# A change to a kernel

A Trainium2 kernel in raw Bass. Each change is traced through the code before it is run; then its result is given, and at the end why.

## The inputs

From the reference program:

~~~python
D_MODEL = 1024
BATCH = 1
SEQ = 256
DEPTH = 2
N_HEADS = 8
N_KV_HEADS = 2
HEAD_DIM = 64
GQA_GROUP = N_HEADS // N_KV_HEADS
WINDOW = 128
ATTN_BLOCK = WINDOW
Q_DIM = N_HEADS * HEAD_DIM
KV_DIM = N_KV_HEADS * HEAD_DIM
N_BUCKETS = 32
MAX_DISTANCE = 128
POOL_WINDOWS = (2, 4, 8, 16)
POOL_GROUPS = 4
POOL_GROUP_DIM = 128
POOL_DIM = POOL_GROUPS * POOL_GROUP_DIM
GMLP_CHUNK = 128
GMLP_GROUPS = 4
GMLP_DIM = 512
GMLP_GROUP_DIM = GMLP_DIM // GMLP_GROUPS
N_BRANCHES = 3
GATE_DIM = N_BRANCHES * D_MODEL
SPLIT_POINTS = (Q_DIM, Q_DIM + KV_DIM, Q_DIM + 2 * KV_DIM, Q_DIM + 2 * KV_DIM + POOL_DIM, Q_DIM + 2 * KV_DIM + POOL_DIM + GMLP_DIM, Q_DIM + 2 * KV_DIM + POOL_DIM + 2 * GMLP_DIM)
IN_DIM = Q_DIM + 2 * KV_DIM + POOL_DIM + 2 * GMLP_DIM + GATE_DIM
PEER_HEADS = 8
N_KEYS = 128
N_EXPERTS = N_KEYS * N_KEYS
PEER_TOPK = 16
PEER_QDIM = 256
PEER_HALF = PEER_QDIM // 2
PEER_BLOCK = 128
EPS = 1e-6
NEG_INF = -1e30
kernel_name = "hybrid_gated_swa_pool_gmlp_peer"
def setup_inputs(seed: int = 0) -> dict:
    key = jax.random.key(seed)
    ks = jax.random.split(key, 24)
    f32 = jnp.float32
    L, D = DEPTH, D_MODEL
    def nrm(k, shape, scale):
        return jax.random.normal(k, shape, f32) * scale
    return {
        "x": nrm(ks[0], (BATCH, SEQ, D), 1.0),
        "rel_bias": nrm(ks[1], (N_BUCKETS, N_HEADS), 0.5),
        "final_gain": 1.0 + nrm(ks[2], (D,), 0.02),
        "attn_norm_gain": 1.0 + nrm(ks[3], (L, D), 0.02),
        "w_in": nrm(ks[4], (L, D, IN_DIM), D ** -0.5),
        "b_gate": nrm(ks[5], (L, GATE_DIM), 0.02),
        "attn_sinks": nrm(ks[6], (L, N_HEADS), 0.5),
        "w_pool": nrm(ks[7], (L, POOL_GROUPS, POOL_GROUP_DIM, POOL_GROUP_DIM), POOL_GROUP_DIM ** -0.5),
        "pool_scale": 1.0 + nrm(ks[8], (L, POOL_DIM), 0.02),
        "gmlp_v_gain": 1.0 + nrm(ks[9], (L, GMLP_DIM), 0.02),
        "w_spatial": nrm(ks[10], (L, GMLP_GROUPS, GMLP_CHUNK, GMLP_CHUNK), GMLP_CHUNK ** -0.5),
        "b_spatial": 1.0 + nrm(ks[11], (L, GMLP_GROUPS, GMLP_CHUNK), 0.02),
        "w_branch_a": nrm(ks[12], (L, Q_DIM, D), Q_DIM ** -0.5),
        "w_branch_b": nrm(ks[13], (L, POOL_DIM, D), POOL_DIM ** -0.5),
        "w_branch_c": nrm(ks[14], (L, GMLP_DIM, D), GMLP_DIM ** -0.5),
        "w_out": nrm(ks[15], (L, D, D), D ** -0.5),
        "ffn_norm_gain": 1.0 + nrm(ks[16], (L, D), 0.02),
        "peer_w_query": nrm(ks[17], (L, D, PEER_HEADS * PEER_QDIM), D ** -0.5),
        "peer_sub_keys1": nrm(ks[18], (L, N_KEYS, PEER_HALF), PEER_HALF ** -0.5),
        "peer_sub_keys2": nrm(ks[19], (L, N_KEYS, PEER_HALF), PEER_HALF ** -0.5),
        "peer_expert_u": nrm(ks[20], (L, N_EXPERTS, D), D ** -0.5),
        "peer_expert_v": nrm(ks[21], (L, N_EXPERTS, D), PEER_HEADS ** -0.5),
    }
def setup_inputs(seed=0):
    import zlib
    import numpy as np
    out = dict(_drawn_inputs(seed))
    spreads = {}
    factors = {'final_gain': 2.777,
     'b_gate': 2.976,
     'attn_sinks': 4.851,
     'gmlp_v_gain': 3.179,
     'b_spatial': 2.674}
    for name, (base, spread) in spreads.items():
        noise = np.random.default_rng([zlib.crc32(name.encode()), seed]).standard_normal(out[name].shape)
        drawn = base * np.exp(spread * noise) if base else spread * noise
        out[name] = __import__('jax').numpy.asarray(drawn.astype(out[name].dtype))
    for name, factor in factors.items():
        out[name] = (out[name] * factor).astype(out[name].dtype)
    return out
~~~

## The kernel

This version passes the check below. Parts that the changes do not touch are left out, as marked.

~~~python
from contextlib import ExitStack
import numpy as np
import concourse.bass as bass
from concourse import mybir
F32 = mybir.dt.float32
F32R = mybir.dt.float32r
U32 = mybir.dt.uint32
ALU = mybir.AluOpType
ACT = mybir.ActivationFunctionType
AX = mybir.AxisListType
P = 128
D = 1024
KD = D // P
S = 256
TT = S // P
DEPTH = 2
HEADS, HD = 8, 64
QC = HEADS * HD // P
WINDOW = 128
BUCKETS, MAX_DIST = 32, 128
GROUPS = 4
POOL_WINDOWS = (2, 4, 8, 16)
PAD = 16
BR = 3
PH, TOPK, NK = 8, 16, 128
HALF_N = 512
EPS = 1e-6
NEG = -1e30
LOW = -3e38
TILE = 1024
RING = 4
STEPS = 4
BODY = 32
T_PARAM = 0
T_Q = T_PARAM + 2
T_K = T_Q + QC
T_V = T_K + 1
T_PZ = T_V + 1
T_GU = T_PZ + GROUPS
T_GV = T_GU + GROUPS
T_MIX = T_GV + 4
MIX_HALF = BR * 6
T_WO = T_MIX + 2 * MIX_HALF
T_WQ = T_WO + 8
T_PU = T_WQ + 2 * PH
PARKED = 40
HELD = 16
EARLY = PARKED + HELD
T_HU = T_PU + PARKED
T_PV = T_HU + HELD
T_HV = T_PV + PARKED
T_MU = T_HV + HELD
NT = T_PU + 2 * NK
assert T_PU % RING == 0 and PARKED % RING == 0 and NK % RING == 0 and RING == 4
MAIN = NK - EARLY
PER = BODY // KD
HIS = NT - 2 - HELD
LOP = T_PV + MAIN
TERMS = ((0, 0), (0, 1), (1, 0))
C_SK = 0
C_WPOOL = C_SK + 2 * NK
C_WSP = C_WPOOL + GROUPS * P
C_AGAIN = C_WSP + GROUPS * P
C_FGAIN = C_AGAIN + KD
C_BGATE = C_FGAIN + KD
C_PSCALE = C_BGATE + BR * KD
C_VGAIN = C_PSCALE + GROUPS
C_SINK = C_VGAIN + GROUPS
C_BSP = C_SINK + HEADS
C_END = C_BSP + GROUPS * P
assert C_END <= 2 * TILE
K_ID = 0
K_IOTA = K_ID + P
K_CINV = K_IOTA + P
K_TRIL = K_CINV + GROUPS * S
K_OH = K_TRIL + P
NDIST = 2 * P + P - 1
K_END = K_OH + NDIST
PLAN = (
# ... lines 80 to 85 left out
NG = len(PLAN)
NBANK = 8
NGV = sum(who == "V" for _, who in PLAN)
NGA = NG - NGV
NCHAIN = 59
NSCAL = 14
def taken_before(group):
    return (sum(who == "V" for _, who in PLAN[:group]), sum(who == "A" for _, who in PLAN[:group]))
def bank_of(group):
    late = first("h2T")
    return group % NBANK if group < late else 4 + (group - late) % 4
def last_in_bank(group):
    if group >= first("h2T"):
        return group - 4 if group - 4 >= first("h2T") else None
    return group - NBANK if group >= NBANK else None
def first(name):
    return [n for n, _ in PLAN].index(name)
def program(nc, x_in, stream, consts_in, rel_in, fgain_in, out):
    ctx = ExitStack()
    with ctx:
        def sb(name, shape, dt=F32):
            return ctx.enter_context(nc.sbuf_tensor(name, shape, dt))
        def sem(name):
            return ctx.enter_context(nc.semaphore(name))
# ... lines 110 to 122 left out
        used = [0]
        def part(*shape, dt=F32, at=None):
            n = int(np.prod(shape))
            a = used[0] if at is None else at
            if at is None:
                used[0] += n
            v = area[:, a:a + n]
            if dt != F32:
                v = v.bitcast(dt)
            if len(shape) == 1:
                return v
            names = [f"a{i}" for i in range(len(shape))]
            return v.rearrange(f"p ({' '.join(names)}) -> p {' '.join(names)}", **dict(zip(names[1:], shape[1:])))
        def halves_part(name, *shape):
            a = used[0]
            used[0] = a + 2 * int(np.prod(shape))
            return nc.alloc_sbuf_tensor_at(name, [P, 2, *shape], F32R, offset=area_base + 4 * a)
        gates_t = area[:, :].rearrange("p (e t) -> p e t", t=S)
# ... lines 141 to 191 left out
        onehot1 = x_row[:, 3 * S:7 * S].rearrange("p (s u k) -> p s u k", s=STEPS, u=2)
        onehot2 = nc.alloc_sbuf_tensor_at("onehot2", [P, STEPS, 2, NK], F32, offset=coef_base)
        bank = [ctx.enter_context(nc.psum_tensor(f"bank{i}", [P, HALF_N], F32)) for i in range(NBANK)]
# ... lines 195 to 201 left out
        scratch = nc.dram_tensor("rel_scratch", (HEADS, P, NDIST), F32).ap()
        held = nc.dram_tensor("held_blocks", (EARLY, P, S), F32).ap()
        ident = ids[:, K_ID:K_ID + P]
        iota = ids[:, K_IOTA:K_IOTA + P]
# ... lines 206 to 245 left out
        square_done = sem("square_done")
        onehot_ready = sem("onehot_ready")
        onehots_ready = sem("onehots_ready")
        outer_done = sem("outer_done")
        table_ready = sem("table_ready")
        act_done = sem("act_done")
        hi_pool = sem("hi_pool")
        held_stored = [sem(f"held_stored{i}") for i in range(2)]
        held_loaded = [sem(f"held_loaded{i}") for i in range(2)]
        product_ready = sem("product_ready")
        coef_hi = sem("coef_hi")
# ... lines 257 to 261 left out
        NQ = S // 2
        NG4 = S // 4
        block = ctx.enter_context(nc.Block())
        @block.sync
        def _(sp):
            sp.dma_start(x[:, :, :], x_in.rearrange("b (t p) d -> p (b t) d", p=P)).then_inc(x_loaded, 16)
# ... lines 268 to 270 left out
            def load(n, s, l):
                sp.dma_start(ring[:, s, :], stream[bass.ds(l * NT + n, 1)].rearrange("a p c -> (a p) c"))\
                    .then_inc(loaded[s], 16)
            for k in range(2):
                sp.sem_inc(held_stored[k], 16)
            with sp.Fori(0, DEPTH) as l:
                sp.wait_ge(lo_pool, l * LOP + 1)
# ... lines 278 to 285 left out
                sp.wait_ge(rel_written, 16)
                sp.dma_start(bias, bass.AP(scratch.tensor, P - 1, [[NDIST - 1, P], [P * NDIST, HEADS], [1, 2 * P]]))\
                    .then_inc(bias_loaded, 16)
                with sp.Fori(2, T_PU // RING + 1) as r:
                    for s in range(RING):
                        sp.wait_ge(lo_pool, l * LOP + r * RING + (s - RING + 2))
                        load(r * RING + s, s, l)
                def store(b, k):
                    sp.wait_ge(act_done, l * NK + b + 1)
                    sp.dma_start(held[bass.ds(b, 1)].rearrange("a p t -> (a p) t"), act[:, k, :])\
                        .then_inc(held_stored[k], 16)
                def load_behind(r, s):
                    sp.wait_ge(lo_pool, l * LOP + r * RING + (T_PU + s + 2))
                    load(r * RING + (T_PU + RING + s), s, l)
                for s in range(RING):
                    load_behind(0, s)
                    if s >= 2:
                        store(s - 2, s % 2)
                with sp.Fori(1, EARLY // RING) as r:
                    for s in range(RING):
                        load_behind(r, s)
                        store(r * RING + (s - 2), s % 2)
                for k in range(2):
                    store(EARLY - 2 + k, k)
                for k in range(2):
                    sp.wait_ge(held_stored[k], l * (8 * EARLY) + 16 * (EARLY // 2 + 1))
                def reload(b, k):
                    sp.dma_start(act[:, k, :], held[bass.ds(b, 1)].rearrange("a p t -> (a p) t")).then_inc(held_loaded[k], 16)
                for k in range(2):
                    reload(k, k)
                def load_v(r, s, more):
                    sp.wait_ge(lo_vector, l * NK + r * RING + (s + 2))
                    load(r * RING + (T_PV + RING + s), s, l)
                    if more:
                        sp.wait_ge(coef_ready, l * NK + r * RING + (s + 1))
                        reload(r * RING + (s + 2), s % 2)
                with sp.Fori(0, EARLY // RING - 1) as r:
                    for s in range(RING):
                        load_v(r, s, True)
                for s in range(RING):
                    load_v(EARLY // RING - 1, s, s < 2)
                for s in range(RING):
                    if s in (0, 1, 3):
                        sp.wait_ge(lo_pool, l * LOP + (T_PV + 1 + (1, 2, 0, 3)[s]))
                    else:
                        sp.wait_ge(lo_vector, l * NK + (EARLY + 2))
                    load(T_MU + RING + s, s, l)
                with sp.Fori(2, 2 * MAIN // RING) as r:
                    for s in range(RING):
                        if s % 2:
                            sp.wait_ge(lo_pool, l * LOP + r * 2 + (T_PV + 1 + (s - 1) // 2))
                        else:
                            sp.wait_ge(lo_vector, l * NK + r * 2 + (EARLY - 1 + s // 2))
                        load(r * RING + (T_MU + s), s, l)
            sp.wait_ge(x_ready, 4 * DEPTH + 4)
            sp.dma_start(ring[:, 0, :], fgain_in).then_inc(fgain_loaded, 16)
# ... lines 342 to 344 left out
            sp.wait_ge(out_written, 16 * TT)
        @block.gpsimd
        def _(pool):
            pool.memset(relx[BUCKETS:BUCKETS + 1, :], NEG).then_inc(rel_low, 1)
            pool.wait_ge(rel_low, 1)
            pool.sem_inc(lo_pool, 1)
            pool.wait_ge(rel_vector, 1)
            pool.wait_ge(loaded[RING - 1], 16)
            pool.dma_start(scratch, relv.unsqueeze(1).to_broadcast([HEADS, P, NDIST])).then_inc(rel_written, 16)
            pool.wait_ge(consts_loaded, 16)
            def subtract(s):
                pool.tensor_tensor(halves[:, s, 1, :], ring[:, s, :], halves[:, s, 0, :].bitcast(F32), ALU.subtract)\
                    .then_inc(lo_pool, 1)
            def low(n, s, l, before=0):
                pool.wait_ge(hi_done, l * HIS + n - (before + 1))
                subtract(s)
            with pool.Fori(0, DEPTH) as l:
                pool.wait_ge(params_ready, l + 1)
                pool.sem_inc(lo_pool, 2)
                low(2, 2, l)
                low(3, 3, l)
# ... lines 366 to 368 left out
                i.then_inc(wsp_ready, 1)
                with pool.Fori(1, T_HU // RING) as r:
                    for s in range(RING):
                        low(r * RING + s, s, l)
                with pool.Fori(0, HELD // RING) as r:
                    for s in range(RING):
                        n = r * RING + (T_HU + s)
# ... lines 376 to 380 left out
                        subtract(s)
                low(T_MU, 0, l, HELD)
                with pool.Fori(0, (MAIN - 1) // 2) as r:
                    low(r * 4 + (T_MU + 1), 1, l, HELD)
                    low(r * 4 + (T_MU + 3), 3, l, HELD)
                low(NT - 3, 1, l, HELD)
        @block.scalar
        def _(a):
            eps = stat[:, 15:16]
            one = stat[:, 12:13]
            def roots(base, wait):
                def squares(i):
                    wait(i)
                    hf, t = divmod(i, TT)
                    h = slice(hf * HALF_N, (hf + 1) * HALF_N)
                    a.activation(hn[:, t, h], x[:, t, h], ACT.Square, accum_out=stat[:, 6 * hf + t:6 * hf + t + 1])\
                        .then_inc(scal, 1)
                a.activation(stat[:, 13:14], one, ACT.Sqrt)
                for i in range(3):
                    squares(i)
                a.wait_ge(scal, base + 3)
                a.activation(stat[:, 0:2], stat[:, 0:2], ACT.Identity, bias=eps, scale=1.0 / D).then_inc(scal, 1)
                squares(3)
                a.wait_ge(scal, base + 5)
                for t in range(TT):
                    i = a.activation(stat[:, 2 + t:3 + t], stat[:, 6 + t:7 + t], ACT.Sqrt, bias=stat[:, t:t + 1],
                                     scale=1.0 / D)
                i.then_inc(root_ready, 1)
            a.wait_ge(chain, 1)
            with a.Fori(0, DEPTH) as l:
                g = [0]
                next_tile = [2]
                def high(n, s):
                    a.wait_ge(loaded[s], l * (16 * NT // RING) + (n - s) * (16 // RING) + 16)
                    a.activation(halves[:, s, 0, :], ring[:, s, :], ACT.Copy).then_inc(hi_done, 1)
                def high_up_to(last):
                    while next_tile[0] <= last:
                        n = next_tile[0]
                        if n >= RING:
                            a.wait_ge(tiles_used, l * NT + (n - RING + 1))
                        high(n, n % RING)
                        next_tile[0] += 1
                def group(name):
                    while PLAN[g[0]][1] != "A":
                        g[0] += 1
                    assert PLAN[g[0]][0] == name, (PLAN[g[0]], name)
                    a.wait_ge(groups_done, l * NG + (g[0] + 1))
                    g[0] += 1
                    return bank[bank_of(g[0] - 1)]
                def high_rows(name):
                    for c in range(4):
                        n, t = divmod(c, TT)
                        a.wait_ge(taken_v, l * NGV + taken_before(first(name) + c + 1)[0])
                        a.activation(hT[:, 0, 4 * n:4 * n + 4, t * P:(t + 1) * P], turned[:, c], ACT.Copy)\
                            .then_inc(hi_rows, 1)
# ... lines 436 to 439 left out
                a.wait_ge(scal, l * NSCAL + 7)
                a.sem_inc(params_ready, 1)
                high_up_to(RING - 1)
                high_rows("h1T")
# ... lines 444 to 478 left out
                for t in range(TT):
                    a.activation(attnT[:, 2 * t:2 * t + 2, :], gv[:, t, :].rearrange("p (c t) -> p c t", c=2), ACT.Square, accum_out=stat[:, 6 + t:7 + t])\
                        .then_inc(scal, 1)
                a.wait_ge(scal, l * NSCAL + 9)
# ... lines 483 to 503 left out
                for h in range(PH):
                    high_up_to(T_WQ + 2 * h + 1 + 3)
                    b = group("qq")
                    a.activation(qqT[:, h], b[:, :].rearrange("p (c t) -> p c t", c=2), ACT.Copy).then_inc(taken_a, 1)
                for n in range(8):
                    b = group("score")
                    a.activation(row[:, n // 4, 2 * (n % 4):2 * (n % 4) + 2].rearrange("p h c k -> p (h c k)"),
                                 b[:, :], ACT.Copy).then_inc(taken_a, 1)
                def gelu(k):
                    a.activation(act[:, k, :], bank_u[k][:, 0:S], ACT.Gelu_apprx_tanh).then_inc(act_done, 1)
                def park(r, s):
                    a.wait_ge(tiles_used, l * NT + r * RING + (T_PU + s + 1))
                    a.wait_ge(held_stored[s % 2], l * (8 * EARLY) + r * (8 * RING) + 16 * (s // 2 + 1))
                    gelu(s % 2)
                high_up_to(T_PU + RING - 1)
                a.activation(stat[:, 13:14], one, ACT.Gelu_apprx_tanh)
                with a.Fori(0, PARKED // RING - 1) as r:
                    for s in range(RING):
                        a.wait_ge(tiles_used, l * NT + r * RING + (T_PU + s + 1))
                        high(r * RING + (T_PU + RING + s), s)
                        park(r, s)
                a.wait_ge(shifted_ready, l + 1)
                a.activation(sel[:, 2], sel[:, 2], ACT.Exp).then_inc(gexp_ready, 1)
                for s in range(RING):
                    if s == RING - 1:
                        for t in range(TT):
                            b = group("sel")
                            a.activation(selT[:, :, t * P:(t + 1) * P], b[:, 0:3 * P].rearrange("p (c t) -> p c t", c=3),
                                         ACT.Copy).then_inc(taken_a, 1)
                    park(PARKED // RING - 1, s)
                a.wait_ge(taken_a, l * NGA + NGA)
                with a.Fori(0, NQ // BODY) as j:
                    def square(q):
                        a.wait_ge(outer_done, l * NQ + j * BODY + (q + 1))
                        a.activation(onehot1[:, q % STEPS, 1, :], iota, ACT.Square,
                                     bias=selT[:, 0, bass.ds(j * (2 * BODY) + (2 * q + 1), 1)], scale=-1.0)\
                            .then_inc(square_done, 1)
                    def onehot(q):
                        a.wait_ge(square_done, l * NQ + j * BODY + (q + 1))
                        rows = onehot1[:, q % STEPS, 1, :]
                        a.activation(rows, rows, ACT.Relu, bias=one, scale=-4.0).then_inc(onehot_ready, 1)
                    def table(g4):
                        a.wait_ge(outer_done, l * NQ + j * BODY + (STEPS + 2 * (g4 + 1)))
                        a.activation(gates_t[:, :, bass.ds(j * (2 * BODY) + 4 * g4, 4)],
                                     bank_g[g4 % 2][:, :].rearrange("p (t e) -> p e t", t=4), ACT.Copy)\
                            .then_inc(table_ready, 1)
                    def hold(i):
                        a.wait_ge(tiles_used, l * NT + j * PER + (T_HU + i + 1))
                        a.wait_ge(held_stored[i % 2], l * (8 * EARLY) + j * (8 * PER) + (8 * PARKED + 16 * (i // 2 + 1)))
                        gelu(i % 2)
                    for q in range(BODY):
                        if q % 2 == 0 and q >= 4:
                            table(q // 2 - 2)
                        square(q)
                        if q >= 1:
                            onehot(q - 1)
                        if q % KD == 3 and q > KD:
                            hold(q // KD - 1)
                    onehot(BODY - 1)
                    table(BODY // 2 - 2)
                    table(BODY // 2 - 1)
                    hold(PER - 1)
                for s in range(RING):
                    a.wait_ge(tiles_used, l * NT + (T_PV - RING + s + 1))
                    high(T_PV + s, s)
                with a.Fori(0, EARLY // RING) as r:
                    for s in range(RING):
                        a.wait_ge(tiles_used, l * NT + r * RING + (T_PV + s + 1))
                        high(r * RING + (T_PV + RING + s), s)
                def main(p, s, block=None, last=False):
                    a.wait_ge(tiles_used, l * NT + p + (T_MU + 1))
                    if not last:
                        high(p + (T_MU + RING), s)
                    if block is not None:
                        k = 1 if s == 1 else 0
                        a.wait_ge(coef_ready, l * NK + block - 1)
                        gelu(k)
                main(0, 0, EARLY)
                with a.Fori(0, MAIN // 2 - 2) as r:
                    main(r * 4 + 1, 1, r * 2 + (EARLY + 1))
                    main(r * 4 + 2, 2)
# ... lines 585 to 589 left out
                main(end + 2, 3, NK - 2)
                main(end + 4, 1, NK - 1, last=True)
            roots(NSCAL * DEPTH, lambda i: a.wait_ge(x_ready, 4 * DEPTH + (i + 1)))
        @block.vector
        def _(v):
            v.memset(stat[:, 12:13], 1.0)
            v.memset(stat[:, 15:16], EPS).then_inc(chain, 1)
            v.sem_inc(lo_vector, 1)
            v.wait_ge(x_loaded, 16)
            v.sem_inc(x_ready, 4)
            v.wait_ge(rel_product, 1)
            v.tensor_copy(relv, bank[0][0:HEADS, 0:NDIST]).then_inc(rel_vector, 1)
            with v.Fori(0, DEPTH) as l:
                links = [1]
                def link(ins):
                    links[0] += 1
                    ins.then_inc(chain, 1)
                    v.wait_ge(chain, l * NCHAIN + links[0])
                g = [0]
                def group(name):
                    while PLAN[g[0]][1] != "V":
                        g[0] += 1
                    assert PLAN[g[0]][0] == name, (PLAN[g[0]], name)
                    v.wait_ge(groups_done, l * NG + (g[0] + 1))
                    g[0] += 1
                    return bank[bank_of(g[0] - 1)]
                def halve(halves, full):
                    link(v.tensor_copy(halves[0], full))
                    return v.tensor_tensor(halves[1], full, halves[0].bitcast(F32), ALU.subtract)
                def transposed(name, col):
                    for n in range(2):
# ... lines 621 to 626 left out
                        for t in range(TT):
                            v.wait_ge(hi_rows, l * 8 + (0 if name == "h1T" else 4) + 2 * n + t + 1)
                            hi, lo = (hT[:, c, 4 * n:4 * n + 4, t * P:(t + 1) * P] for c in range(2))
                            i = v.tensor_tensor(lo, turned[:, 2 * n + t], hi.bitcast(F32), ALU.subtract)
                        i.then_inc(scaled, 1)
                def rstd(n, at, to):
                    v.wait_ge(root_ready, l * 3 + n)
                    v.reciprocal(stat[:, to:to + 2], stat[:, at:at + 2]).then_inc(rstd_ready, 1)
                    v.wait_ge(rstd_ready, l * 3 + n)
                def diagonals():
                    for t in range(TT):
                        i = v.tensor_scalar(diag[:, t, :], ident, stat[:, 4 + t:5 + t], None, ALU.mult)
                    i.then_inc(diag_ready, 1)
# ... lines 640 to 644 left out
                for blk, lg, per in ((0, lg0, 4), (1, lg1, 2)):
                    for n in range(HEADS // per):
# ... lines 647 to 650 left out
                        i.then_inc(taken_v, 1)
                    v.wait_ge(taken_v, l * NGV + (6 if blk == 0 else 10))
                    o = blk * 32
                    link(v.tensor_reduce(small[:, o:o + 8], lg, AX.X, ALU.max))
# ... lines 655 to 734 left out
                def then_search(ins):
                    links[0] += 1
                    ins.then_inc(chain, 1)
                    v.wait_ge(chain, l * NCHAIN + links[0])
                    v.memset(stat[:, 14:15], 0.0)
# ... lines 740 to 742 left out
                for k in range(2):
# ... lines 744 to 749 left out
                    if k == 0:
                        for t, h, c in rows:
                            i = v.match_replace(row[:, t, h, c, :], val[:, t, h, c, 0:8], row[:, t, h, c, :], LOW)
                        then_search(i)
# ... lines 754 to 775 left out
                i.then_inc(shifted_ready, 1)
                v.tensor_scalar(ca.rearrange("p t h j -> p (t h j)"), ci.rearrange("p t h j -> p (t h j)"), 4, None,
                                ALU.logical_shift_right)
                link(v.tensor_scalar(cb.rearrange("p t h j -> p (t h j)"), ci.rearrange("p t h j -> p (t h j)"), 15, None,
                                     ALU.bitwise_and))
                v.tensor_copy(caf, ca)
                link(v.tensor_copy(cbf, cb))
                for c, rank in ((0, caf), (1, cbf)):
                    for t in range(TT):
                        link(v.tensor_tensor(eq, rank[:, t].unsqueeze(3).to_broadcast([P, PH, TOPK, TOPK]),
                                             iota[:, 0:TOPK].unsqueeze(1).unsqueeze(1).to_broadcast([P, PH, TOPK, TOPK]),
                                             ALU.is_equal))
                        link(v.tensor_tensor(eq, eq, idf[:, t, :, c, :].unsqueeze(2).to_broadcast([P, PH, TOPK, TOPK]),
                                             ALU.mult))
# ... lines 790 to 792 left out
                link(v.tensor_reduce(gs, gate, AX.X, ALU.add))
                link(v.reciprocal(gs, gs))
                for t in range(TT):
                    i = v.tensor_tensor(gate[:, t], gate[:, t], gs[:, t].unsqueeze(2).to_broadcast([P, PH, TOPK]), ALU.mult)
                i.then_inc(sel_ready, 1)
                with v.Fori(0, NQ // BODY) as j:
                    v.wait_ge(taken_a, l * NGA + NGA)
                    def onehots(q):
                        s = q % STEPS
                        v.wait_ge(outer_done, l * NQ + j * BODY + (q + 1))
                        for u in range(2):
                            key1, key2, weight = (selT[:, c, bass.ds(j * (2 * BODY) + (2 * q + u), 1)] for c in range(3))
                            if u == 0:
                                v.tensor_scalar(onehot1[:, s, 0, :], iota, key1, None, ALU.is_equal)
                            i = v.tensor_scalar(onehot2[:, s, u, :], iota, key2, weight, ALU.is_equal, ALU.mult)
                        i.then_inc(onehots_ready, 1)
                    for q in range(BODY):
                        onehots(q)
                def low(b, n, s):
                    v.wait_ge(hi_done, l * HIS + n - (HELD + 1))
                    v.tensor_tensor(halves[:, s, 1, :], ring[:, s, :], halves[:, s, 0, :].bitcast(F32), ALU.subtract)\
                        .then_inc(lo_vector, 1)
                def gated(b, k, n, s, used_at, held=False):
                    low(b, n, s)
                    if held:
                        v.wait_ge(held_loaded[k], l * (8 * EARLY) + (b - k) * 8 + 16)
                    else:
                        v.wait_ge(act_done, l * NK + b + 1)
                    full = act[:, k, :]
                    v.tensor_tensor(full, full, gates_t[:, bass.ds(b, 1), :].rearrange("p e t -> p (e t)"),
                                    ALU.mult).then_inc(product_ready, 1)
                    v.wait_ge(product_ready, l * NK + b + 1)
                    v.wait_ge(tiles_used, l * NT + used_at)
                    v.tensor_copy(coef[:, k, 0, :], full).then_inc(coef_hi, 1)
                    v.wait_ge(coef_hi, l * NK + b + 1)
                    v.tensor_tensor(coef[:, k, 1, :], full, coef[:, k, 0, :].bitcast(F32), ALU.subtract)\
                        .then_inc(coef_ready, 1)
                with v.Fori(0, EARLY // RING) as r:
                    v.wait_ge(table_ready, l * NG4 + NG4)
                    for s in range(RING):
                        b = r * RING + s
                        gated(b, s % 2, b + T_PV, s, b + (T_PV - 1), held=True)
                gated(EARLY, 0, T_MU + 2, 2, T_MU - 1)
                gated(EARLY + 1, 1, T_MU + 4, 0, T_MU)
                with v.Fori(1, MAIN // 2 - 1) as r:
                    for k in range(2):
                        gated(r * 2 + (EARLY + k), k, r * 4 + (T_MU + 2 + 2 * k), (2, 0)[k], r * 4 + (T_MU - 1 + 2 * k))
                gated(NK - 2, 0, NT - 2, 2, NT - 5)
                gated(NK - 1, 1, NT - 1, 3, NT - 3)
                v.wait_ge(tiles_used, l * NT + NT)
                for hf in range(2):
                    for t in range(TT):
                        v.tensor_copy(x[:, t, hf * HALF_N:(hf + 1) * HALF_N], acc[2 * t + hf][:, :]).then_inc(x_ready, 1)
                v.wait_ge(x_ready, l * 4 + 8)
# ... lines 847 to 851 left out
            for t in range(TT):
                v.scalar_tensor_tensor(x[:, t, :], x[:, t, :], stat[:, 4 + t:5 + t], ring[:, 0, :], ALU.mult, ALU.mult)\
                    .then_inc(out_ready, 1)
        @block.tensor
        def _(pe):
            pe.sem_inc(outer_done, STEPS)
            pe.wait_ge(consts_loaded, 16)
            pe.wait_ge(rel_loaded, 32)
            pe.wait_ge(rel_low, 1)
            pe.matmul(bank[0][0:HEADS, 0:NDIST], relx, oh, start=True, stop=True).then_inc(rel_product, 1)
            pe.wait_ge(rel_vector, 1)
            with pe.Fori(0, DEPTH) as l:
                g = [0]
                def group(name):
                    assert PLAN[g[0]][0] == name, (PLAN[g[0]], name)
                    prev = last_in_bank(g[0])
                    if prev is not None:
                        tv, ta = taken_before(prev + 1)
                        if PLAN[prev][1] == "V":
                            pe.wait_ge(taken_v, l * NGV + tv)
                        else:
                            pe.wait_ge(taken_a, l * NGA + ta)
                    g[0] += 1
                    return bank[bank_of(g[0] - 1)]
                def tile(n, k):
                    pe.wait_ge(lo_pool, l * LOP + n + 2)
                    return halves[:, n % RING].rearrange("p h (k c) -> p h k c", k=k)
                def product(o, stationary, moving, begin=True, end=True):
                    for n, (a, b) in enumerate(TERMS):
                        i = pe.matmul(o, stationary[a], moving[b], start=begin and n == 0, stop=end and n == len(TERMS) - 1)
                        first_of = i if n == 0 else first_of
                    return first_of, i
                def columns(n, o, second=None):
                    w = tile(n, KD)
                    for k in range(KD):
                        if second is not None and k == KD // 2:
                            pe.wait_ge(scaled, second)
                        one, i = product(o, (w[:, 0, k], w[:, 1, k]), (hT[:, 0, k], hT[:, 1, k]), k == 0, k == KD - 1)
                        if k == 0:
                            one.then_inc(tiles_used, 1)
                    return i
                def transpose_rows(name):
                    for n in range(2):
                        for t in range(TT):
                            b = group(name)
                            for k in range(4):
                                i = pe.matmul(b[:, k * P:(k + 1) * P], x[:, t, (4 * n + k) * P:(4 * n + k + 1) * P],
                                              diag[:, t, :], start=True, stop=True)
                            i.then_inc(groups_done, 1)
# ... lines 901 to 1041 left out
                for n in range(8):
                    b = group("score")
                    for u in range(2):
                        for c in range(2):
                            h, t = 2 * (n % 4) + u, n // 4
                            i = pe.matmul(b[:, (2 * u + c) * NK:(2 * u + c + 1) * NK], qqT[:, h, c, t * P:(t + 1) * P],
                                          par[:, C_SK + c * NK:C_SK + (c + 1) * NK], start=True, stop=True)
                    i.then_inc(groups_done, 1)
                def u_product(s, k, opens=False, chunks=range(KD)):
                    w = halves[:, s].rearrange("p h (k c) -> p h k c", k=KD)
                    for c in chunks:
                        one, i = product(bank_u[k][:, 0:S], (w[:, 0, c], w[:, 1, c]), (hT[:, 0, c], hT[:, 1, c]), c == 0,
                                         c == KD - 1)
                        if opens and c == 0:
                            one.then_inc(tiles_used, 1)
                    if chunks[-1] == KD - 1:
                        i.then_inc(tiles_used, 1)
                def v_product(b, s, k):
                    pe.wait_ge(lo_vector, l * NK + b + 2)
                    pe.wait_ge(coef_ready, l * NK + b + 1)
                    for t in range(TT):
                        for a, e in TERMS:
                            for hf in range(2):
                                i = pe.matmul(acc[2 * t + hf][:, :], coef[:, k, a, t * P:(t + 1) * P],
                                              halves[:, s, e, hf * HALF_N:(hf + 1) * HALF_N], start=False, stop=True,
                                              skip_group_check=True)
                    i.then_inc(tiles_used, 1)
                pe.wait_ge(taken_a, l * NGA + NGA - 2)
                for s in range(RING):
                    pe.wait_ge(lo_pool, l * LOP + (T_PU + s + 2))
                    if s >= 2:
                        pe.wait_ge(act_done, l * NK + (s - 1))
                    u_product(s, s % 2, opens=s == 0)
                def parked(r, s):
                    pe.wait_ge(lo_pool, l * LOP + r * RING + (T_PU + s + 2))
                    pe.wait_ge(act_done, l * NK + r * RING + (s - 1))
                    u_product(s, s % 2)
                with pe.Fori(1, PARKED // RING - 1) as r:
                    for s in range(RING):
                        parked(r, s)
                for s in range(RING):
                    if s == RING - 1:
                        pe.wait_ge(sel_ready, l + 1)
                        for t in range(TT):
                            b = group("sel")
                            for c in range(3):
                                i = pe.transpose(b[:, c * P:(c + 1) * P], sel[:, c, t, :], ident)
                            i.then_inc(groups_done, 1)
                        assert g[0] == NG
                    parked(PARKED // RING - 1, s)
                with pe.Fori(0, NQ // BODY) as j:
                    for q in range(BODY):
                        s, g4 = q % STEPS, q // 2
                        pe.wait_ge(onehots_ready, l * NQ + j * BODY + (q + 1))
                        pe.wait_ge(onehot_ready, l * NQ + j * BODY + (q + 1))
                        if q % 2 == 0 and g4 >= 2:
                            pe.wait_ge(table_ready, l * NG4 + j * (BODY // 2) + (g4 - 1))
                        for u in range(2):
                            o = (2 * q + u) % 4 * NK
                            i = pe.matmul(bank_g[g4 % 2][:, o:o + NK], onehot1[:, s, u, :], onehot2[:, s, u, :],
                                          start=True, stop=True)
                        i.then_inc(outer_done, 1)
                        if q % 2 == 0:
                            continue
                        block_of, c = q // KD, q % KD - 1
                        if c == 0:
                            pe.wait_ge(lo_pool, l * LOP + j * PER + (T_HU + block_of + 2))
                            pe.wait_ge(act_done, l * NK + j * PER + (PARKED + block_of - 1))
                        u_product(block_of, block_of % 2, chunks=[c, c + 1])
                with pe.Fori(0, EARLY // RING) as r:
                    for s in range(RING):
                        v_product(r * RING + s, s, s % 2)
                def u_main(b, s, k):
                    pe.wait_ge(lo_pool, l * LOP + b + (T_PV - EARLY + 2))
                    pe.wait_ge(act_done, l * NK + b - 1)
                    u_product(s, k)
                u_main(EARLY, 0, 0)
                with pe.Fori(0, MAIN // 2 - 1) as r:
                    u_main(r * 2 + (EARLY + 1), 1, 1)
                    v_product(r * 2 + EARLY, 2, 0)
# ... lines 1122 to 1126 left out
def shape_constants():
# ... lines 1128 to 1134 left out
    for j in range(NDIST):
# ... lines 1136 to 1138 left out
        elif dist < exact:
            b = dist
        else:
            b = min(BUCKETS - 1, exact + int(np.log(dist / exact) / np.log(MAX_DIST / exact) * (BUCKETS - exact)))
        c[b, K_OH + j] = 1.0
    return c
def lay_out(inp):
# ... lines 1146 to 1149 left out
    def cols(w, c0, n):
        return w[:, c0:c0 + n * P].reshape(KD, P, n, P).transpose(2, 1, 0, 3).reshape(n, P, TILE)
    for l in range(DEPTH):
# ... lines 1153 to 1158 left out
        for c, name, k in ((C_AGAIN, "attn_norm_gain", KD), (C_FGAIN, "ffn_norm_gain", KD), (C_BGATE, "b_gate", BR * KD),
                           (C_PSCALE, "pool_scale", GROUPS), (C_VGAIN, "gmlp_v_gain", GROUPS)):
            par[:, c:c + k] = inp[name][l].reshape(k, P).T
        par[:, C_SINK:C_SINK + HEADS] = inp["attn_sinks"][l][None]
        par[:, C_BSP:C_BSP + GROUPS * P] = inp["b_spatial"][l].reshape(1, -1)
        o[T_PARAM:T_Q] = par.reshape(P, 2, TILE).transpose(1, 0, 2)
# ... lines 1165 to 1174 left out
            for br in range(BR):
                t0 = T_MIX + hf * MIX_HALF + br * 6
                o[t0:t0 + 4] = cols(w, c0 + br * D + hf * HALF_N, 4)
                wb = branch[br][:, hf * HALF_N:(hf + 1) * HALF_N]
                o[t0 + 4:t0 + 6] = wb.reshape(4, P, 2, S).transpose(2, 1, 0, 3).reshape(2, P, TILE)
        o[T_WO:T_WQ] = inp["w_out"][l].reshape(4, 2, P, 2, HALF_N).transpose(3, 0, 2, 1, 4).reshape(8, P, TILE)
        o[T_WQ:T_PU] = cols(inp["peer_w_query"][l], 0, 2 * PH)
        u = inp["peer_expert_u"][l].reshape(NK, NK, KD, P)
        v = inp["peer_expert_v"][l].reshape(NK, NK, D)
        u = u.transpose(1, 3, 2, 0).reshape(NK, P, TILE)
        v = v.transpose(1, 0, 2)
        o[T_PU:T_PV] = u[:EARLY]
        o[T_PV:T_MU] = v[:EARLY]
        o[T_MU] = u[EARLY]
        o[T_MU + 1:NT - 1:2] = u[EARLY + 1:]
        o[T_MU + 2:NT - 1:2] = v[EARLY:-1]
        o[NT - 1] = v[-1]
    return out.reshape(DEPTH * NT, P, TILE)
def kernel(**inputs):
    import concourse.bacc as bacc
    from concourse.bass_utils import run_bass_kernel_spmd
    inp = {k: np.ascontiguousarray(a) for k, a in inputs.items()}
    arrays = {
        "x": inp["x"],
        "stream": lay_out(inp),
        "consts": shape_constants(),
        "rel_bias": inp["rel_bias"],
        "final_gain": np.ascontiguousarray(np.broadcast_to(inp["final_gain"][None], (P, D))),
    }
    nc = bacc.Bacc("TRN2", target_bir_lowering=False, num_devices=1)
    args = [nc.dram_tensor(f"in_{n}", a.shape, mybir.dt.from_np(a.dtype), kind="ExternalInput").ap()
            for n, a in arrays.items()]
    out = nc.dram_tensor("out_y", (1, S, D), F32, kind="ExternalOutput").ap()
# ... lines 1208 to 1211 left out
~~~

## The check

Each version is built for the chip and then run in the instruction-level simulator with its race detector on. The run must end, and the outputs must be finite and agree with the reference within bounds. A version can fail by a data race, a semaphore race, a deadlock, NaN or inf, wrong values, a read of memory that it has not written, or a refusal by the build. The simulator fills memory that was never written with NaN and refuses most reads of bytes that still belong to an earlier tile.

## Change 1, to the kernel above

~~~diff
--- before.py
+++ after.py
@@ -305,20 +305,14 @@
                     for s in range(RING):
                         load_behind(r, s)
                         store(r * RING + (s - 2), s % 2)
-                for k in range(2):
-                    store(EARLY - 2 + k, k)
-                for k in range(2):
-                    sp.wait_ge(held_stored[k], l * (8 * EARLY) + 16 * (EARLY // 2 + 1))
                 def reload(b, k):
                     sp.dma_start(act[:, k, :], held[bass.ds(b, 1)].rearrange("a p t -> (a p) t")).then_inc(held_loaded[k], 16)
-                for k in range(2):
-                    reload(k, k)
                 def load_v(r, s, more):
                     sp.wait_ge(lo_vector, l * NK + r * RING + (s + 2))
                     load(r * RING + (T_PV + RING + s), s, l)
                     if more:
                         sp.wait_ge(coef_ready, l * NK + r * RING + (s + 1))
-                        reload(r * RING + (s + 2), s % 2)
+                        reload(r * RING + s, s % 2)
                 with sp.Fori(0, EARLY // RING - 1) as r:
                     for s in range(RING):
                         load_v(r, s, True)
@@ -406,6 +400,7 @@
                     i = a.activation(stat[:, 2 + t:3 + t], stat[:, 6 + t:7 + t], ACT.Sqrt, bias=stat[:, t:t + 1],
                                      scale=1.0 / D)
                 i.then_inc(root_ready, 1)
+            a.sem_inc(table_ready, 2)
             a.wait_ge(chain, 1)
             with a.Fori(0, DEPTH) as l:
                 g = [0]
@@ -513,7 +508,7 @@
                     a.activation(act[:, k, :], bank_u[k][:, 0:S], ACT.Gelu_apprx_tanh).then_inc(act_done, 1)
                 def park(r, s):
                     a.wait_ge(tiles_used, l * NT + r * RING + (T_PU + s + 1))
-                    a.wait_ge(held_stored[s % 2], l * (8 * EARLY) + r * (8 * RING) + 16 * (s // 2 + 1))
+                    a.wait_ge(held_stored[s % 2], l * (8 * (EARLY - 2)) + r * (8 * RING) + 16 * (s // 2 + 1))
                     gelu(s % 2)
                 high_up_to(T_PU + RING - 1)
                 a.activation(stat[:, 13:14], one, ACT.Gelu_apprx_tanh)
@@ -533,14 +528,13 @@
                     park(PARKED // RING - 1, s)
                 a.wait_ge(taken_a, l * NGA + NGA)
                 with a.Fori(0, NQ // BODY) as j:
-                    def square(q):
+                    def onehot(q):
                         a.wait_ge(outer_done, l * NQ + j * BODY + (q + 1))
-                        a.activation(onehot1[:, q % STEPS, 1, :], iota, ACT.Square,
+                        rows = onehot1[:, q % STEPS, 1, :]
+                        a.activation(rows, iota, ACT.Square,
                                      bias=selT[:, 0, bass.ds(j * (2 * BODY) + (2 * q + 1), 1)], scale=-1.0)\
                             .then_inc(square_done, 1)
-                    def onehot(q):
-                        a.wait_ge(square_done, l * NQ + j * BODY + (q + 1))
-                        rows = onehot1[:, q % STEPS, 1, :]
+                        a.wait_ge(square_done, l * NG4 + j * (BODY // 2) + (q // 2 + 1))
                         a.activation(rows, rows, ACT.Relu, bias=one, scale=-4.0).then_inc(onehot_ready, 1)
                     def table(g4):
                         a.wait_ge(outer_done, l * NQ + j * BODY + (STEPS + 2 * (g4 + 1)))
@@ -549,17 +543,15 @@
                             .then_inc(table_ready, 1)
                     def hold(i):
                         a.wait_ge(tiles_used, l * NT + j * PER + (T_HU + i + 1))
-                        a.wait_ge(held_stored[i % 2], l * (8 * EARLY) + j * (8 * PER) + (8 * PARKED + 16 * (i // 2 + 1)))
+                        a.wait_ge(held_stored[i % 2], l * (8 * (EARLY - 2)) + j * (8 * PER) + (8 * PARKED + 16 * (i // 2 + 1)))
                         gelu(i % 2)
                     for q in range(BODY):
                         if q % 2 == 0 and q >= 4:
                             table(q // 2 - 2)
-                        square(q)
-                        if q >= 1:
-                            onehot(q - 1)
+                        if q % 2:
+                            onehot(q)
                         if q % KD == 3 and q > KD:
                             hold(q // KD - 1)
-                    onehot(BODY - 1)
                     table(BODY // 2 - 2)
                     table(BODY // 2 - 1)
                     hold(PER - 1)
@@ -802,8 +794,8 @@
                         v.wait_ge(outer_done, l * NQ + j * BODY + (q + 1))
                         for u in range(2):
                             key1, key2, weight = (selT[:, c, bass.ds(j * (2 * BODY) + (2 * q + u), 1)] for c in range(3))
-                            if u == 0:
-                                v.tensor_scalar(onehot1[:, s, 0, :], iota, key1, None, ALU.is_equal)
+                            if q % 2 == 0 or u == 0:
+                                v.tensor_scalar(onehot1[:, s, u, :], iota, key1, None, ALU.is_equal)
                             i = v.tensor_scalar(onehot2[:, s, u, :], iota, key2, weight, ALU.is_equal, ALU.mult)
                         i.then_inc(onehots_ready, 1)
                     for q in range(BODY):
@@ -812,14 +804,14 @@
                     v.wait_ge(hi_done, l * HIS + n - (HELD + 1))
                     v.tensor_tensor(halves[:, s, 1, :], ring[:, s, :], halves[:, s, 0, :].bitcast(F32), ALU.subtract)\
                         .then_inc(lo_vector, 1)
-                def gated(b, k, n, s, used_at, held=False):
+                def gated(b, k, n, s, used_at, block=None, last=False):
                     low(b, n, s)
-                    if held:
-                        v.wait_ge(held_loaded[k], l * (8 * EARLY) + (b - k) * 8 + 16)
+                    if block is not None and not last:
+                        v.wait_ge(held_loaded[k], l * (8 * (EARLY - 2)) + (b - k) * 8)
                     else:
-                        v.wait_ge(act_done, l * NK + b + 1)
+                        v.wait_ge(act_done, l * NK + (b if block is None else block) + 1)
                     full = act[:, k, :]
-                    v.tensor_tensor(full, full, gates_t[:, bass.ds(b, 1), :].rearrange("p e t -> p (e t)"),
+                    v.tensor_tensor(full, full, gates_t[:, bass.ds(b if block is None else block, 1), :].rearrange("p e t -> p (e t)"),
                                     ALU.mult).then_inc(product_ready, 1)
                     v.wait_ge(product_ready, l * NK + b + 1)
                     v.wait_ge(tiles_used, l * NT + used_at)
@@ -827,11 +819,13 @@
                     v.wait_ge(coef_hi, l * NK + b + 1)
                     v.tensor_tensor(coef[:, k, 1, :], full, coef[:, k, 0, :].bitcast(F32), ALU.subtract)\
                         .then_inc(coef_ready, 1)
-                with v.Fori(0, EARLY // RING) as r:
-                    v.wait_ge(table_ready, l * NG4 + NG4)
+                v.wait_ge(table_ready, l * NG4 + (NG4 + 2))
+                for s in range(RING):
+                    gated(s, s % 2, s + T_PV, s, s + (T_PV - 1), block=(s - 2) % EARLY, last=s < 2)
+                with v.Fori(1, EARLY // RING) as r:
                     for s in range(RING):
                         b = r * RING + s
-                        gated(b, s % 2, b + T_PV, s, b + (T_PV - 1), held=True)
+                        gated(b, s % 2, b + T_PV, s, b + (T_PV - 1), block=r * RING + (s - 2))
                 gated(EARLY, 0, T_MU + 2, 2, T_MU - 1)
                 gated(EARLY + 1, 1, T_MU + 4, 0, T_MU)
                 with v.Fori(1, MAIN // 2 - 1) as r:
@@ -1093,9 +1087,10 @@
                     for q in range(BODY):
                         s, g4 = q % STEPS, q // 2
                         pe.wait_ge(onehots_ready, l * NQ + j * BODY + (q + 1))
-                        pe.wait_ge(onehot_ready, l * NQ + j * BODY + (q + 1))
-                        if q % 2 == 0 and g4 >= 2:
-                            pe.wait_ge(table_ready, l * NG4 + j * (BODY // 2) + (g4 - 1))
+                        if q % 2:
+                            pe.wait_ge(onehot_ready, l * NG4 + j * (BODY // 2) + (q // 2 + 1))
+                        if q % 2 == 0:
+                            pe.wait_ge(table_ready, l * NG4 + j * (BODY // 2) + (g4 + 1))
                         for u in range(2):
                             o = (2 * q + u) % 4 * NK
                             i = pe.matmul(bank_g[g4 % 2][:, o:o + NK], onehot1[:, s, u, :], onehot2[:, s, u, :],
@@ -1184,7 +1179,8 @@
         u = u.transpose(1, 3, 2, 0).reshape(NK, P, TILE)
         v = v.transpose(1, 0, 2)
         o[T_PU:T_PV] = u[:EARLY]
-        o[T_PV:T_MU] = v[:EARLY]
+        o[T_PV:T_PV + 2] = v[EARLY - 2:EARLY]
+        o[T_PV + 2:T_MU] = v[:EARLY - 2]
         o[T_MU] = u[EARLY]
         o[T_MU + 1:NT - 1:2] = u[EARLY + 1:]
         o[T_MU + 2:NT - 1:2] = v[EARLY:-1]
~~~

### Trace

1. Hunks in order.
 - SP: the stores of blocks 54 and 55, the `held_stored` waits and the two opening reloads go. `reload` inside `load_v` now names block `r*RING+s`. Touches `act`, `held`, `held_stored`, `held_loaded`.
 - Scalar: `a.sem_inc(table_ready, 2)` once, before the layer loop.
 - `park` and `hold`: the layer stride of `held_stored` becomes 8*54.
 - Scalar one-hots: square and relu are fused into `onehot(q)`, run only for odd q. `square_done` and `onehot_ready` advance 64 a layer.
 - Vector: `onehot1[:, s, 1, :]` is also built when q is even.
 - `gated`: block is separated from position; positions 0 and 1 wait on `act_done`, positions 2 to 55 on `held_loaded`. The `table_ready` wait is hoisted, with +2.
 - PE: `onehot_ready` on odd q only; `table_ready` on every even q.
 - `lay_out`: tiles T_PV, T_PV+1 carry v[54], v[55], then v[0..53].

2. Store counts. The prologue stores blocks 0, 1. The loop r=1..13 stores 4r+s-2, which is 2..53. That is 54 stores, 27 for each parity, 27*16 = 432 = 8*54 per layer, plus the opening 16. `park` for block 4r+s waits 432l+32r+16(s//2+1). Block 0: 16, met by the opening increment. Block 2: 32, store of block 0. Layer 1, block 0: 448 = 16+432, every layer 0 store. `hold` for block 40 (j=0, i=0): 320+16 = 336 = 16*21, so 20 stores on parity 0 (blocks 0..38). Block 54 (j=3, i=2): 96+320+32 = 448, all 27; block 55 the same on parity 1. The stride is consistent.

3. Question: with the SP wait on `held_stored` gone, can `reload(0,0)` read DRAM before its store has landed? It waits `coef_ready >= 128l+1`. Position 0 sets that only after V's `act_done >= 128l+54+1`; gelu of block 54 waited for all parity 0 stores. `reload(1,1)` waits `coef_ready >= 2`, which needs `act_done >= 56`, hence all parity 1 stores. Completion semaphores link DMA, scalar, vector and SP the whole way, so the order survives without the removed line.

4. Reload counts. r=0..12 gives blocks 0..51; r=13 with `s < 2` gives 52, 53. Each parity has 27, 432 a layer. V's wait is 432l+(b-k)*8: position 2 gives 16 (block 0), position 3 gives 16 on parity 1 (block 1), position 30 gives 240 = 15 reloads (block 28 is the 15th), position 54 gives 432 (block 52), position 55 gives 54*8 = 432 (block 53). Two reloads of one parity cannot overlap in flight: reload(b+2) needs `coef_ready` b+3, and position b+2 waited for reload b. No partial sums of two DMAs can meet a wait.

5. Contents of `act`. Block 54 goes to `gelu(0)`, 55 to `gelu(1)`. Positions 0, 1 use k=0, 1. Store 52 has completed before gelu 54 overwrites `act[0]`, by step 2, so V's in-place product has no DMA reader beside it. The reload of block b overwrites `act[b%2]` after `coef_ready` b+1, attached to the last reader of `full` at position b. Gelu 56 into `act[0]` waits `coef_ready >= 55`, covering position 54; gelu 57 waits 56. Layer 1's store into held[52], [53] follows V's waits at positions 54 and 55 of layer 0.

6. Block against weights. Position 0: block (0-2)%56 = 54, gate row 54, tile T_PV = v[54]. Position 1: 55. Position 2: block 0, v[0]. Position 55: r=13, s=3, block 53, tile T_PV+55 = v[53], and T_MU = T_PV+56. The two slice assignments have 2 and 54 rows. `block=0` is handled by `is None`, so it does not fall back to b. The call at s=2, 3 has `last` false and so takes the reload wait. PE's `v_product(b)` consumes coefficient and tile by position; only the order of summation changes.

7. Circular waiting at the turn. SP `load_v(0,0)` needs `lo_vector >= 2`, given by `low` in gated(0), which precedes any act wait. For position 2, `low` runs first, then V waits `held_loaded[0] >= 16`; SP issued reload(0) after coefficient 0, and `load_v(0,1)` needs low(1) and coefficient 1, `load_v(0,2)` low(2) and coefficient 2. At position 3, reload(1) was issued before `load_v(0,2)`. Last trip: position 54 needs reload 52 behind low(52) and coefficient 52. No cycle.

8. `table_ready`. Value after layer l: 2+64(l+1); V waits 64l+66, every table of the layer. PE at even q waits 64l+16j+g4+1. l=0, j=0: g4=0 needs 1, g4=1 needs 2, met by the opening 2. g4=2 needs 3, table 0 read out of `bank_g[0]`. j=1, g4=0: 17 = 2+15, table 14, the last user of `bank_g[0]`; g4=1: 18, table 15. Layer 1, g4=0: 65 = 2+63, met. Can the scalar engine be stuck short of it? `table(14)` and `table(15)` need `outer_done` up to 4+32, all of which PE issues with no wait on tables 14, 15. In the body, table(0) at q=4 needs outers 0, 1, and PE reaches these with onehot(1) done. So the counts close without a hang.

9. One-hots. Scalar odd q: square then relu in place, with `square_done >= 64l+16j+q//2+1`: q=1 gives 1, q=3 gives 2, q=31 gives 16; next j starts at 17. One increment for each odd q. PE's `onehot_ready` wait is identical in form. The slot is q%4 in {1,3}; the write waits `outer_done >= q+1`, which with the opening 4 means outer q-4 finished. V writes u=1 only in slots 0 and 2, after the same `outer_done` wait, and `onehots_ready` hangs on the later, in-order VectorE instruction. Thus no slot has two writers, and each u=1 row is written before PE reads it. Values: is_equal gives 1 or 0, as relu(1-4d*d) does on integers.

10. Did the dropped even-q `onehot_ready` wait protect something else? At q=0 it implied that scalar had passed `taken_a` = all, so bank reads were done. `onehots_ready` comes from V, which itself waits `taken_a >= l*NGA+NGA`; the same fact reaches PE. For j>=1 the bank read is covered by step 8. The Trainium skill's PSUM page asks for guarding by bank and quadrant, and these waits do that between scalar reads and PE writes of `bank_g`.

11. `hold` timing. hold(0) at q=11 follows onehot(11), and needs u block 0, finished by PE at q=7. PE q=17 needs `act_done` 41, i.e. hold(0); q=25 needs hold(1), at scalar q=19. hold(3) needs PE q=31, whose onehot(31) is already issued. `hold(3)` of j=0 holds back onehot(1) of j=1, not any PE work it needs. Stores: SP waits `act_done` in block order, unaffected.

12. Aliasing of `x_row`: its definition is left out. The new V writes lie in the same `onehot1` window where V already wrote u=0 and come after the same `taken_a` wait. Scalar wrote u=1 there under that wait too. Operands are fp32 SBUF with [P,1] pointer scalars, the same form as the adjoining instruction, and step 9 gave their readers.

13. Weighing. No fault was found on a printed line. The riskiest access is `reload(0,0)` from `held` without its own store wait, closed by `act_done` 55 behind `held_stored` 448 in `hold`. Next is V's direct read of `act[:, 0, :]` for block 54, closed by the `act_done` wait. The remaining doubt lies in hidden aliases. The forecast is a pass.

Verdict before the run: it passes the check (chance of passing: 90 in 100).

### Result

The version passed the check.

## Why change 1 passed

A near version failed with a data race:

~~~text
PsumBankConflict: PSUM bank conflict (core 0): PE WRITE(bank4) and the earlier Activation READ(bank4) both use PSUM bank 4, partitions 0-31, and nothing orders them: the earlier instruction is Activation instruction #321 and engine PE is only synchronized with Activation instructions through #320.
Prior Instruction I-2085 : ACT Activation out=[dt.float32@area_set:R[Activation_tmp_2083][[32768, 128], [256, 128], [1, 4]]] in=[dt.float32@bank4_set:[[512, 128], [1, 128], [128, 4]], 0, 1, 0] func=ActivationFunctionType.Copy  update:S[table_ready]++1
[cut]
~~~

From that version to this one:

~~~diff
--- before.py
+++ after.py
@@ -401,4 +401,5 @@
                                      scale=1.0 / D)
                 i.then_inc(root_ready, 1)
+            a.sem_inc(table_ready, 2)
             a.wait_ge(chain, 1)
             with a.Fori(0, DEPTH) as l:
@@ -819,5 +820,5 @@
                     v.tensor_tensor(coef[:, k, 1, :], full, coef[:, k, 0, :].bitcast(F32), ALU.subtract)\
                         .then_inc(coef_ready, 1)
-                v.wait_ge(table_ready, l * NG4 + NG4)
+                v.wait_ge(table_ready, l * NG4 + (NG4 + 2))
                 for s in range(RING):
                     gated(s, s % 2, s + T_PV, s, s + (T_PV - 1), block=(s - 2) % EARLY, last=s < 2)
@@ -1089,6 +1090,6 @@
                         if q % 2:
                             pe.wait_ge(onehot_ready, l * NG4 + j * (BODY // 2) + (q // 2 + 1))
-                        if q % 2 == 0 and g4 >= 2:
-                            pe.wait_ge(table_ready, l * NG4 + j * (BODY // 2) + (g4 - 1))
+                        if q % 2 == 0:
+                            pe.wait_ge(table_ready, l * NG4 + j * (BODY // 2) + (g4 + 1))
                         for u in range(2):
                             o = (2 * q + u) % 4 * NK
~~~

The easiest place to break was the turn from one `j` to the next, where PE reuses `bank_g[0]` and `bank_g[1]` while the scalar engine's last two `table` reads of the previous trip may still be running.

In the kernel before the change, the even-q `onehot_ready` wait covered it. At j=1, q=0 it needed 33, and that increment sits on a scalar instruction behind `table(14)` and `table(15)`. The change drops the wait on even q. The near version kept `if q % 2 == 0 and g4 >= 2:`, so at g4=0 no wait covered the read by `table(14)`. At g4=1 PE had already passed the q=1 `onehot_ready` wait (17), whose increment sits behind both table reads, so the open access was to `bank_g[0]`.

Its message fits: an `ACT.Copy` that updates `table_ready` reads bank4, PE writes bank4, and PE is synchronized only through #320. Likely #320 is the relu of `onehot(31)` and #321 is `table(14)`. The definition of `bank_g` is left out.

This version waits `table_ready` at `(g4 + 1)` on every even q, with two opening increments. At l=0, j=1, g4=0 needs 17 = 2+15 (table 14) and g4=1 needs 18 (table 15). Layer 1 starts at 65 = 2+63. Vector's `NG4 + 2` keeps its wait on all 64 tables.

The deciding rule, two engines on one bank and quadrant must be ordered, comes from the message and from the skill's PSUM page.

On a chip. No chip run of this version is shown, and a pass in the simulator leaves that open.

The trace in hindsight. Step 8 decided it: it counted `table_ready` across the `j` turn (17 and 18) and across the layer (65), and it showed that PE reaches outer 31 without waiting on tables 14 and 15. Step 10 tied the dropped even-q wait to that count. Recounted, the 54 stores and 54 reloads (432 for each parity), the 448 in `hold`, and the one-hot counts also hold. Step 13 ranked `reload(0,0)` as the riskiest access; the near version's fault lay at the table banks, which step 8 had closed. Step 12 rested partly on the left-out definition of `x_row`. The result settles that doubt about hidden aliases as far as the simulator's detector sees.

To carry over. When a change makes a cross-engine wait rarer, list every earlier instruction the old wait also covered, and check the first trips of the next loop pass, where PSUM banks last read at the end of the previous pass are written again.
